# A change to a kernel

A Trainium2 kernel in Tile. Each change is traced through the code before it is run; then its result is given, and at the end why.

## The inputs

From the reference program:

~~~python
D_MODEL = 1024
BATCH = 1
SEQ = 1024
DEPTH = 1
D_MIX = D_MODEL
SB_HEADS = 8
SB_HEAD_DIM = 64
D_SB = SB_HEADS * SB_HEAD_DIM
D_RG = D_MIX - D_SB
RG_BLOCKS = 8
RG_BLOCK_DIM = D_RG // RG_BLOCKS
CONV_WIDTH = 4
RG_C = 8.0
D_IN_PROJ = 3 * D_SB + 2 * D_RG
Q_BLOCK = 128
PEER_HEADS = 8
PEER_N_KEYS = 128
PEER_N_EXPERTS = PEER_N_KEYS * PEER_N_KEYS
PEER_D_KEY = 256
PEER_HALF = PEER_D_KEY // 2
PEER_TOPK = 16
TOKEN_CHUNK = 128
EPS = 1e-6
kernel_name = "hymba_stickbreak_rglru_peer"
_drawn_inputs = setup_inputs
def setup_inputs(seed: int = 0) -> dict:
    key = jax.random.key(seed)
    ks = jax.random.split(key, 24)
    f32 = jnp.float32
    def nrm(k, shape, scale):
        return jax.random.normal(k, shape, f32) * scale
    def gain(k, shape):
        return 1.0 + 0.02 * jax.random.normal(k, shape, f32)
    u_a = jax.random.uniform(ks[11], (DEPTH, D_RG), f32, 0.9, 0.999)
    a_base = u_a ** (1.0 / RG_C)
    rg_lambda = jnp.log(a_base) - jnp.log1p(-a_base)
    return {
        "x": jax.random.normal(ks[0], (BATCH, SEQ, D_MODEL), f32),
        "norm_mix": gain(ks[1], (DEPTH, D_MODEL)),
        "w_in": nrm(ks[2], (DEPTH, D_MODEL, D_IN_PROJ), D_MODEL ** -0.5),
        "q_norm": gain(ks[3], (DEPTH, SB_HEAD_DIM)),
        "k_norm": gain(ks[4], (DEPTH, SB_HEAD_DIM)),
        "conv_w": nrm(ks[5], (DEPTH, CONV_WIDTH, D_RG), CONV_WIDTH ** -0.5),
        "conv_b": nrm(ks[6], (DEPTH, D_RG), 0.01),
        "rg_w_a": nrm(ks[7], (DEPTH, RG_BLOCKS, RG_BLOCK_DIM, RG_BLOCK_DIM), RG_BLOCK_DIM ** -0.5),
        "rg_b_a": nrm(ks[8], (DEPTH, D_RG), 0.01),
        "rg_w_x": nrm(ks[9], (DEPTH, RG_BLOCKS, RG_BLOCK_DIM, RG_BLOCK_DIM), RG_BLOCK_DIM ** -0.5),
        "rg_b_x": nrm(ks[10], (DEPTH, D_RG), 0.01),
        "rg_lambda": rg_lambda,
        "out_norm_sb": gain(ks[12], (DEPTH, D_SB)),
        "out_norm_rg": gain(ks[13], (DEPTH, D_RG)),
        "w_out": nrm(ks[14], (DEPTH, D_MIX, D_MODEL), D_MIX ** -0.5),
        "norm_ffn": gain(ks[15], (DEPTH, D_MODEL)),
        "peer_w_query": nrm(ks[16], (DEPTH, D_MODEL, PEER_HEADS, PEER_D_KEY), D_MODEL ** -0.5),
        "peer_sub_keys": nrm(ks[17], (DEPTH, PEER_HEADS, 2, PEER_N_KEYS, PEER_HALF), PEER_HALF ** -0.5),
        "peer_u": nrm(ks[18], (DEPTH, PEER_N_EXPERTS, D_MODEL), D_MODEL ** -0.5),
        "peer_v": nrm(ks[19], (DEPTH, PEER_N_EXPERTS, D_MODEL), PEER_HEADS ** -0.5),
    }
def setup_inputs(seed=0):
    import zlib
    import numpy as np
    out = dict(_drawn_inputs(seed))
    spreads = {}
    factors = {'q_norm': 4.887,
     'k_norm': 5.635,
     'rg_b_a': 24.264,
     'rg_b_x': 8.0,
     'out_norm_sb': 10.563,
     'out_norm_rg': 10.247,
     'norm_ffn': 10.064}
    for name, (base, spread) in spreads.items():
        noise = np.random.default_rng([zlib.crc32(name.encode()), seed]).standard_normal(out[name].shape)
        drawn = base * np.exp(spread * noise) if base else spread * noise
        out[name] = __import__('jax').numpy.asarray(drawn.astype(out[name].dtype))
    for name, factor in factors.items():
        out[name] = (out[name] * factor).astype(out[name].dtype)
    return out
~~~

## The kernel

This version passes the check below.

~~~python
from contextlib import ExitStack
import concourse.bass as bass
import concourse.tile as tile
from concourse import mybir
from concourse._compat import with_exitstack
F32 = mybir.dt.float32
F32R = mybir.dt.float32r
BF16 = mybir.dt.bfloat16
I32 = mybir.dt.int32
U32 = mybir.dt.uint32
AF = mybir.ActivationFunctionType
OP = mybir.AluOpType
AX = mybir.AxisListType
PSUM = bass.MemoryType.PSUM
P = 128
S = 1024
D = 1024
DK = D // P
H = 8
HD = 64
EPS = 1e-6
NEG = -3.0e38
TOPK = 16
NSLOT = 128
NT = S // P
NA = 6
NBUF = 6
NDT = 4
TB = 32
GE = 4
V_GMIX, V_QG, V_KG, V_CW, V_CB, V_BA, V_BX, V_LAM = 0, 8, 9, 10, 26, 30, 34, 38
N_VEC = 42
@with_exitstack
def layer(ctx, tc, x, w_in, w_out, w_q, vecs, rows, rga, rgx, skT, eu, ev, euT, out,
          groups=((0, 1, 2, 3), (4, 5, 6, 7)), dbg=None):
    nc = tc.nc
    dbg = dbg or {}
    cp = ctx.enter_context(tc.tile_pool(name="consts", bufs=1, side="left"))
    gat = ctx.enter_context(tc.tile_pool(name="gat", bufs=1, side="left"))
    actp = ctx.enter_context(tc.tile_pool(name="actp", bufs=1, side="left"))
    wp = ExitStack()
    pp = ExitStack()
    wk = wp.enter_context(tc.tile_pool(name="wk", bufs=1, side="right"))
    sp_ = ExitStack()
    keep = sp_.enter_context(tc.tile_pool(name="keep", bufs=1, side="right"))
    vec = cp.tile([P, N_VEC], F32, name="vec")
    nc.sync.dma_start(vec, vecs)
    sb_row = cp.tile([P, 512], F32, name="sb_row")
    nc.sync.dma_start(sb_row, rows[0:1, D:D + 512].to_broadcast([P, 512]))
    rg_g = cp.tile([P, 4], F32, name="rg_g")
    nc.sync.dma_start(rg_g, rows[0, D + 512:D + 1024].rearrange("(k p) -> p k", p=P))
    wab = []
    for nm, src in (("wa", rga), ("wx", rgx)):
        w = cp.tile([P, 4, P], F32, name=nm)
        nc.vector.memset(w, 0.0)
        for s in range(2):
            nc.sync.dma_start(w[s * 64:(s + 1) * 64, :, s * 64:(s + 1) * 64], src[s * 64:(s + 1) * 64])
        wab.append(w)
    ji = cp.tile([P, P], I32, name="ji")
    nc.gpsimd.iota(ji, pattern=[[1, P]], base=0, channel_multiplier=-1)
    ident = cp.tile([P, P], F32, name="ident")
    nc.vector.tensor_scalar(ident, ji, 0.0, None, op0=OP.is_equal)
    ident_b = cp.tile([P, P], BF16, name="ident_b")
    nc.vector.tensor_scalar(ident_b, ji, 0.0, None, op0=OP.is_equal)
    cmask = cp.tile([P, P], BF16, name="cmask")
    nc.vector.tensor_scalar(cmask, ji, 0.0, -1.0e30, op0=OP.is_ge, op1=OP.mult)
    ones = cp.tile([P, P], F32, name="ones")
    nc.vector.memset(ones, 1.0)
    zero = cp.tile([P, 1], F32, name="zero")
    nc.vector.memset(zero, 0.0)
    eps = cp.tile([P, 1], F32, name="eps")
    nc.vector.memset(eps, EPS)
    i16 = cp.tile([P, 16], BF16, name="i16")
    ii16 = cp.tile([P, 16], I32, name="ii16")
    nc.gpsimd.iota(ii16, pattern=[[1, 16]], base=0, channel_multiplier=0)
    nc.vector.tensor_copy(i16, ii16)
    iof = cp.tile([P, P], F32, name="iof")
    ioi = cp.tile([P, P], I32, name="ioi")
    nc.gpsimd.iota(ioi, pattern=[[1, P]], base=0, channel_multiplier=0)
    nc.vector.tensor_copy(iof, ioi)
    qkg = cp.tile([P, 2], F32, name="qkg")
    nc.vector.tensor_scalar(qkg[:, 0:1], vec[:, V_QG:V_QG + 1], 0.125, None, op0=OP.mult)
    nc.vector.tensor_copy(qkg[:, 1:2], vec[:, V_KG:V_KG + 1])
    lam = vec[:, V_LAM:V_LAM + 4]
    sp = cp.tile([P, 4, 4], F32, name="sp")
    nc.scalar.activation(sp[:, 0], lam, AF.Abs)
    nc.scalar.activation(sp[:, 1], sp[:, 0], AF.Exp, scale=-1.0)
    nc.scalar.activation(sp[:, 2], sp[:, 1], AF.Ln, bias=ones[:, 0:1])
    nc.vector.tensor_scalar(sp[:, 3], lam, -1.0, 0.0, op0=OP.mult, op1=OP.max)
    cs = cp.tile([P, 2, 4], F32, name="cs")
    nc.vector.tensor_tensor(cs[:, 1], sp[:, 2], sp[:, 3], op=OP.add)
    nc.vector.tensor_scalar(cs[:, 0], cs[:, 1], -8.0, None, op0=OP.mult)
    nc.vector.tensor_scalar(cs[:, 1], cs[:, 1], 8.0, None, op0=OP.mult)
    kT = keep.tile([P, 4, S], F32, name="kT")
    vt = keep.tile([P, NT, 512], F32, name="vt")
    xr_tail = keep.tile([P, 4, 3], F32, name="xr_tail")
    nc.vector.memset(xr_tail, 0.0)
    hs_tail = keep.tile([P, 4, 1], F32, name="hs_tail")
    nc.vector.memset(hs_tail, 0.0)
    ps = pp.enter_context(tc.tile_pool(name="ps", bufs=1, space=PSUM))
    gw = sp_.enter_context(tc.tile_pool(name="gw", bufs=1, side="right"))
    stream = sp_.enter_context(tc.tile_pool(name="stream", bufs=1, side="right"))
    dr = ctx.enter_context(tc.tile_pool(name="dr", bufs=1, space=bass.MemoryType.DRAM))
    x1d = [dr.tile([P, D], F32, name=f"x1d{i}") for i in range(NT)]
    h2d = [dr.tile([P, D], F32, name=f"h2d{i}") for i in range(NT)]
    def bank(name, tag="mm", bufs=4):
        return ps.tile([P, 512], F32, tag=tag, name=name, bufs=bufs)
    def big(name, cols=D, dtype=F32):
        return wk.tile([P, cols], dtype, tag="A", name=name, bufs=NA)
    def half(name, cols=512):
        return wk.tile([P, cols], F32, tag="B", name=name, bufs=NBUF)
    def split(hi, lo, src):
        nc.scalar.activation(hi, src, AF.Copy)
        nc.vector.tensor_tensor(lo, src, hi.bitcast(F32), op=OP.subtract)
    def stream_w(w, c0, nc_, k0, nk, name):
        raw = stream.tile([P, nk, nc_], F32, tag="wraw", name=name + "r", bufs=2)
        nc.sync.dma_start(raw, w[k0 * P:(k0 + nk) * P, c0:c0 + nc_].rearrange("(k p) n -> p k n", p=P))
        hi = stream.tile([P, nk, nc_], F32R, tag="whi", name=name + "h", bufs=2)
        lo = stream.tile([P, nk, nc_], F32R, tag="wlo", name=name + "l", bufs=2)
        split(hi, lo, raw)
        return hi, lo
    def rstd_of(ss, n):
        nc.scalar.activation(ss, ss, AF.Sqrt, scale=1.0 / n, bias=eps[:ss.shape[0], 0:1])
        nc.vector.reciprocal(ss, ss)
    def mm3(dst, a, b, first=True, last=True):
        n = len(a)
        i = 0
        for u, v in ((1, 0), (0, 1), (0, 0)):
            for k in range(n):
                nc.tensor.matmul(dst, a[k][u], b[k][v], start=first and i == 0, stop=last and i == 3 * n - 1)
                i += 1
    def tokens_mm(act, tiles_n, w, c0, name):
        acc = [bank(name) for _ in range(tiles_n)]
        for q in range(2):
            wh, wl = stream_w(w, c0, 256, 4 * q, 4, name)
            wr = [(wh[:, k, :], wl[:, k, :]) for k in range(4)]
            for i in range(tiles_n):
                al = [(act[0][:, 4 * q + k, i * P:(i + 1) * P], act[1][:, 4 * q + k, i * P:(i + 1) * P]) for k in range(4)]
                mm3(acc[i][:, :256], al, wr, first=q == 0, last=q == 1)
        return acc
    def chans_mm(act, T, w, c0, name):
        wh, wl = stream_w(w, c0, P, 0, DK, name)
        dst = bank(name)
        mm3(dst[:, :T], [(wh[:, k, :], wl[:, k, :]) for k in range(DK)],
            [(act[0][:, k, :], act[1][:, k, :]) for k in range(DK)])
        return dst
    def norm_T(xt, row, act, t, k0, nk, h):
        n = nk * P
        ss = wk.tile([P, 1], F32, tag="ss", name="ss", bufs=6)
        sq = big("sq")
        nc.scalar.activation(sq[:, :n], xt, AF.Square, accum_out=ss)
        rstd_of(ss, n)
        nc.vector.scalar_tensor_tensor(h, xt, ss, row, op0=OP.mult, op1=OP.mult)
        for c in range(nk // 4):
            pt = ps.tile([P, 4, P], F32, tag="tp", name="pt", bufs=2)
            for k in range(4):
                nc.tensor.transpose(pt[:, k, :], h[:, (4 * c + k) * P:(4 * c + k + 1) * P], ident)
            d = slice(k0 + 4 * c, k0 + 4 * c + 4)
            split(act[0][:, d, t * P:(t + 1) * P], act[1][:, d, t * P:(t + 1) * P], pt)
    topk_out = {}
    def group(g, tiles):
        n = len(tiles)
        T = n * P
        t0 = tiles[0] * P
        act = [actp.tile([P, DK, T], F32R, tag=f"act{i}", name=f"act{i}") for i in range(2)]
        org = gw.tile([P, 4, T], F32, name="org")
        qT = gw.tile([P, 4, T], F32, name="qT")
        mix_row = big("mix_row")
        nc.sync.dma_start(mix_row, rows[0:1, 2 * D:3 * D].to_broadcast([P, D]))
        for i, tl in enumerate(tiles):
            xt = big("xt")
            nc.sync.dma_start(xt, x[tl * P:(tl + 1) * P, :])
            norm_T(xt, mix_row, act, i, 0, 8, big("hrow"))
        for c in (2, 3, 0, 1, 4, 5):
            isv, isk, cc = c >= 4, c // 2 == 1, c % 2
            acc = tokens_mm(act, n, w_in, c * 256, "pq")
            if isv:
                for i, tl in enumerate(tiles):
                    nc.scalar.activation(vt[:, tl, cc * 256:(cc + 1) * 256], acc[i][:, :256], AF.Copy)
                continue
            st = wk.tile([P, n * 4], F32, tag="qkst", name="qkst", bufs=2)
            raw = big("qkraw").rearrange("p (a c) -> p a c", c=256)
            for i in range(n):
                sq = half("qksq")
                nc.scalar.activation(sq[:, :256], acc[i][:, :256], AF.Square)
                nc.scalar.activation(raw[:, i, :], acc[i][:, :256], AF.Copy)
                nc.vector.tensor_reduce(st[:, 4 * i:4 * i + 4], sq[:, :256].rearrange("p (h d) -> p h d", d=HD), axis=AX.X, op=OP.add)
            rstd_of(st, HD)
            rv = raw[:, :n, :].rearrange("p a (h d) -> p (a h) d", d=HD)
            nc.vector.tensor_tensor(rv, rv, st[:, :, None].to_broadcast([P, n * 4, HD]), op=OP.mult)
            dst, off = (kT, t0) if isk else (qT, 0)
            for i in range(n):
                pt = ps.tile([P, 4, P], F32, tag="tp", name="pt", bufs=2)
                for k in range(2):
                    nc.tensor.transpose(pt[:, k, :], raw[:, i, k * P:(k + 1) * P], ident)
                nc.scalar.activation(dst[:, 2 * cc:2 * cc + 2, off + i * P:off + (i + 1) * P], pt[:, 0:2, :], AF.Copy,
                                     scale=qkg[:, int(isk):int(isk) + 1])
        for e in range(4):
            px = chans_mm(act, T, w_in, 1536 + e * P, "px")
            xrg = wk.tile([P, 3 + T], F32, tag="xrg", name="xrg", bufs=2)
            nc.vector.tensor_copy(xrg[:, 0:3], xr_tail[:, e, :])
            nc.scalar.activation(xrg[:, 3:], px[:, :T], AF.Copy)
            nc.vector.tensor_copy(xr_tail[:, e, :], xrg[:, T:T + 3])
            pg = chans_mm(act, T, w_in, 2048 + e * P, "pg")
            gg = half("gg")
            nc.scalar.activation(gg[:, :T], pg[:, :T], AF.Gelu_apprx_tanh)
            xc = half("xc")[:, :T]
            nc.vector.tensor_scalar(xc, xrg[:, 0:T], vec[:, V_CW + 4 * e:V_CW + 4 * e + 1], vec[:, V_CB + e:V_CB + e + 1],
                                    op0=OP.mult, op1=OP.add)
            for j in range(1, 4):
                nc.vector.scalar_tensor_tensor(xc, xrg[:, j:j + T], vec[:, V_CW + 4 * e + j:V_CW + 4 * e + j + 1], xc,
                                               op0=OP.mult, op1=OP.add)
            gates = []
            for wgt, vb, nm in ((wab[0], V_BA, "r"), (wab[1], V_BX, "i")):
                pa = bank("pa")
                nc.tensor.matmul(pa[:, :T], wgt[:, e, :], xc, start=True, stop=True)
                gt = half("gate" + nm)[:, :T]
                nc.scalar.activation(gt, pa[:, :T], AF.Sigmoid, bias=vec[:, vb + e:vb + e + 1])
                gates.append(gt)
            r, ig = gates
            th = half("th")[:, :T]
            nc.scalar.activation(th, r, AF.Tanh, scale=cs[:, 1, e:e + 1])
            a = half("a")[:, :T]
            nc.scalar.activation(a, r, AF.Exp, scale=cs[:, 0, e:e + 1])
            nc.scalar.activation(r, a, AF.Square)
            nc.vector.scalar_tensor_tensor(th, r, 1.0, th, op0=OP.add, op1=OP.mult)
            nc.scalar.activation(th, th, AF.Sqrt)
            nc.vector.tensor_tensor(ig, ig, xc, op=OP.mult)
            nc.vector.tensor_tensor(ig, ig, th, op=OP.mult)
            nc.vector.tensor_tensor_scan(xc, a, ig, hs_tail[:, e, :], op0=OP.mult, op1=OP.add)
            nc.vector.tensor_copy(hs_tail[:, e, :], xc[:, T - 1:T])
            nc.vector.tensor_tensor(org[:, e, :], xc, gg[:, :T], op=OP.mult)
        for i, tl in enumerate(tiles):
            N = (tl + 1) * P
            osb = half("osb")
            for h in range(H):
                pr, pp = h // 2, slice((h % 2) * HD, (h % 2) * HD + HD)
                be, om, pc = big("be"), big("om"), big("pc")
                for c0 in range(0, N, 512):
                    w = min(512, N - c0)
                    z = bank("z")
                    diag = c0 + w == N
                    nc.tensor.matmul(z[:, :w], qT[pp, pr, i * P:(i + 1) * P], kT[pp, pr, c0:c0 + w], start=True, stop=not diag)
                    if diag:
                        nc.tensor.matmul(z[:, w - P:w], ident_b, cmask, start=False, stop=True)
                    nc.scalar.activation(be[:, c0:c0 + w], z[:, :w], AF.Sigmoid)
                    nc.scalar.activation(om[:, c0:c0 + w], z[:, :w], AF.Sigmoid, scale=-1.0)
                nc.vector.memset(pc[:, N - 1:N], 1.0)
                nc.vector.tensor_tensor_scan(pc[:, N - 2::-1], om[:, N - 1:0:-1], zero.to_broadcast([P, N - 1]), 1.0,
                                             op0=OP.mult, op1=OP.add)
                nc.vector.tensor_tensor(be[:, :N], be[:, :N], pc[:, :N], op=OP.mult)
                wT = big("wT").rearrange("p (j q) -> p j q", q=P)
                for j0 in range(0, tl + 1, 4):
                    m = min(4, tl + 1 - j0)
                    pt = ps.tile([P, 4, P], F32, tag="tp", name="pt", bufs=2)
                    for j in range(m):
                        nc.tensor.transpose(pt[:, j, :], be[:, (j0 + j) * P:(j0 + j + 1) * P], ident)
                    nc.scalar.activation(wT[:, j0:j0 + m, :], pt[:, :m, :], AF.Copy)
                po = bank("po", "po", 2)
                for j in range(tl + 1):
                    nc.tensor.matmul(po[:, :HD], wT[:, j, :], vt[:, j, h * HD:(h + 1) * HD], start=j == 0, stop=j == tl)
                nc.scalar.activation(osb[:, h * HD:(h + 1) * HD], po[:, :HD], AF.Copy)
            norm_T(osb, sb_row, act, i, 0, 4, osb)
        pn = bank("pn")
        for e in range(4):
            sq = half("rsq")[:, :T]
            nc.scalar.activation(sq, org[:, e, :], AF.Square)
            nc.tensor.matmul(pn[:, :T], ones, sq, start=e == 0, stop=e == 3)
        rr = half("rr")[:, :T]
        nc.scalar.activation(rr, pn[:, :T], AF.Sqrt, scale=1.0 / 512, bias=eps[:, 0:1])
        nc.vector.reciprocal(rr, rr)
        for e in range(4):
            nc.vector.scalar_tensor_tensor(org[:, e, :], org[:, e, :], rg_g[:, e:e + 1], rr, op0=OP.mult, op1=OP.mult)
            split(act[0][:, 4 + e, :], act[1][:, 4 + e, :], org[:, e, :])
        x1 = []
        for i, tl in enumerate(tiles):
            t = big("x1")
            nc.sync.dma_start(t, x[tl * P:(tl + 1) * P, :])
            x1.append(t)
        for c in range(4):
            acc = tokens_mm(act, n, w_out, c * 256, "pm")
            for i in range(n):
                d = x1[i][:, c * 256:(c + 1) * 256]
                nc.vector.tensor_tensor(d, acc[i][:, :256], d, op=OP.add)
        ffn_row = big("ffn_row")
        nc.sync.dma_start(ffn_row, rows[0:1, 0:D].to_broadcast([P, D]))
        for i, tl in enumerate(tiles):
            nc.sync.dma_start(x1d[tl], x1[i])
            h2 = big("h2")
            norm_T(x1[i], ffn_row, act, i, 0, 8, h2)
            nc.sync.dma_start(h2d[tl], h2)
        tv = [wk.tile([P, 16, 16], F32, tag="tv", name="tv", bufs=n) for _ in range(n)]
        ti = [wk.tile([P, 16, 16], U32, tag="ti", name="ti", bufs=n) for _ in range(n)]
        for hp in range(16):
            pq = chans_mm(act, T, w_q, hp * P, "pqq")
            qq = half("qq")
            nc.scalar.activation(qq[:, :T], pq[:, :T], AF.Copy)
            skh = wk.tile([P, P], F32, tag="skh", name="skh", bufs=2)
            nc.sync.dma_start(skh, skT[:, hp, :])
            sc = bank("sc")
            for i in range(n):
                nc.tensor.matmul(sc[:, i * P:(i + 1) * P], qq[:, i * P:(i + 1) * P], skh, start=True, stop=True)
            ssb = half("ssb")
            nc.scalar.activation(ssb[:, :T], sc[:, :T], AF.Copy)
            for i in range(n):
                sx = ssb[:, i * P:(i + 1) * P]
                for r in range(2):
                    v8 = tv[i][:, hp, 8 * r:8 * r + 8]
                    nc.vector.max(v8, sx)
                    nc.vector.max_index(ti[i][:, hp, 8 * r:8 * r + 8], v8, sx)
                    if r == 0:
                        nc.vector.match_replace(sx, v8, sx, NEG)
        for i, tl in enumerate(tiles):
            ca = big("cand")[:, :640].rearrange("p (h a b) -> p h a b", h=8, a=10)
            nc.vector.memset(ca, NEG)
            s1, s2 = tv[i][:, 0::2, :], tv[i][:, 1::2, :]
            def outer(dst, a0, na, nb):
                sh = [P, 8, na, nb]
                if na == 1:
                    nc.vector.tensor_tensor(dst, s1[:, :, a0:a0 + 1].to_broadcast([P, 8, nb]), s2[:, :, 0:nb], op=OP.add)
                elif nb == 1:
                    nc.vector.tensor_tensor(dst, s1[:, :, a0:a0 + na], s2[:, :, 0:1].to_broadcast([P, 8, na]), op=OP.add)
                else:
                    nc.vector.tensor_tensor(dst, s1[:, :, a0:a0 + na, None].to_broadcast(sh), s2[:, :, None, 0:nb].to_broadcast(sh), op=OP.add)
            outer(ca[:, :, 0:2, :].rearrange("p h a b -> p h (a b)"), 0, 1, 16)
            outer(ca[:, :, 2, :], 1, 1, 8)
            outer(ca[:, :, 3, 0:5], 2, 1, 5)
            outer(ca[:, :, 4, 0:4], 3, 1, 4)
            outer(ca[:, :, 5, 0:3], 4, 1, 3)
            outer(ca[:, :, 6:9, 0:2], 5, 3, 2)
            outer(ca[:, :, 9, :], 8, 8, 1)
            bv = wk.tile([P, 8, 16], F32, tag="bv", name="bv", bufs=2)
            bi = wk.tile([P, 8, 16], U32, tag="bi", name="bi", bufs=2)
            for h in range(8):
                cx = ca[:, h].rearrange("p a b -> p (a b)")
                for r in range(2):
                    v8 = bv[:, h, 8 * r:8 * r + 8]
                    nc.vector.max(v8, cx)
                    nc.vector.max_index(bi[:, h, 8 * r:8 * r + 8], v8, cx)
                    if r == 0:
                        nc.vector.match_replace(cx, v8, cx, NEG)
            ri = wk.tile([P, 2, 8, 16], I32, tag="ri", name="ri", bufs=1)
            bii = bi.bitcast(I32)
            nc.vector.tensor_scalar(ri[:, 0], bii, 3, None, op0=OP.logical_shift_right)
            nc.vector.tensor_scalar(ri[:, 1], bii, 7, None, op0=OP.bitwise_and)
            fr = big("fr").rearrange("p (s h k) -> p s h k", s=8, h=8)
            nc.vector.tensor_scalar(fr[:, 0], ri[:, 0], -1.0, 0.0, op0=OP.add, op1=OP.max)
            nc.vector.scalar_tensor_tensor(fr[:, 1], ri[:, 0], 9.0, ri[:, 1], op0=OP.is_equal, op1=OP.mult)
            nc.vector.tensor_scalar(fr[:, 2], ri[:, 0], 1.0, 8.0, op0=OP.is_equal, op1=OP.mult)
            nc.vector.tensor_tensor(fr[:, 3], ri[:, 1], fr[:, 1], op=OP.subtract)
            ab = wk.tile([P, 2, 8, 16], BF16, tag="ab", name="ab", bufs=1)
            nc.vector.tensor_tensor(ab[:, 0], fr[:, 0], fr[:, 1], op=OP.add)
            nc.vector.tensor_tensor(ab[:, 1], fr[:, 2], fr[:, 3], op=OP.add)
            tb = wk.tile([P, 8, 2, 16], BF16, tag="tb", name="tb", bufs=1)
            nc.vector.tensor_copy(tb, ti[i].rearrange("p (h s) k -> p h s k", s=2))
            ij = gat.tile([P, 2, 8, 16], F32, tag="ij", name="ij", bufs=n)
            for s in range(2):
                oh = big("oh", 2048, BF16).rearrange("p (h a b) -> p h a b", h=8, a=16)
                sh = [P, 8, 16, 16]
                nc.vector.tensor_tensor(oh.rearrange("p h a b -> p (h a) b"), ab[:, s].rearrange("p h k -> p (h k)")[:, :, None].to_broadcast([P, 128, 16]),
                                        i16[:, None, :].to_broadcast([P, 128, 16]), op=OP.is_equal)
                nc.vector.tensor_tensor(oh, oh, tb[:, :, s, None, :].to_broadcast(sh), op=OP.mult)
                nc.vector.tensor_reduce(ij[:, s].rearrange("p h k -> p (h k)"), oh.rearrange("p h a b -> p (h a) b"), axis=AX.X, op=OP.add)
            idx = gat.tile([P, NSLOT], I32, tag="idx", name="idx", bufs=NT)
            nc.vector.scalar_tensor_tensor(idx, ij[:, 0].rearrange("p h k -> p (h k)"), 128.0, ij[:, 1].rearrange("p h k -> p (h k)"),
                                           op0=OP.mult, op1=OP.add)
            gtl = gat.tile([P, 8, 16], F32, tag="g", name="g", bufs=NT)
            nc.vector.tensor_tensor(gtl, bv, bv[:, :, 0:1].to_broadcast([P, 8, 16]), op=OP.subtract)
            nc.scalar.activation(gtl, gtl, AF.Exp)
            gs = wk.tile([P, 8], F32, tag="gs", name="gs", bufs=2)
            nc.vector.tensor_reduce(gs, gtl, axis=AX.X, op=OP.add)
            nc.vector.reciprocal(gs, gs)
            nc.vector.tensor_tensor(gtl, gtl, gs[:, :, None].to_broadcast([P, 8, 16]), op=OP.mult)
            topk_out[tl] = (idx, gtl, ij)
            if "x1" in dbg:
                nc.sync.dma_start(dbg["x1"][tl * P:(tl + 1) * P, :], x1[i])
                nc.sync.dma_start(dbg["idx"][tl * P:(tl + 1) * P, :], idx)
                nc.sync.dma_start(dbg["g"][tl * P:(tl + 1) * P, :], gtl.rearrange("p h k -> p (h k)"))
        return act
    NB = 16
    def gather_tile(tl, pools):
        idx, gtl, _ = topk_out[tl]
        gf = gtl.rearrange("p h k -> p (h k)")
        y = pools[-1].tile([P, D], F32, tag="y", name="y", bufs=1)
        nc.sync.dma_start(y, x1d[tl])
        h2 = pools[-1].tile([P, D], F32, tag="h2", name="h2", bufs=1)
        nc.sync.dma_start(h2, h2d[tl])
        for b in range(NSLOT // NB):
            sl = slice(b * NB, (b + 1) * NB)
            dots = gat.tile([P, NB], F32, tag="dots", name="dots", bufs=3)
            for s in range(b * NB, (b + 1) * NB):
                u = pools[s % len(pools)].tile([P, D], F32, tag="u", name="u", bufs=2)
                nc.gpsimd.indirect_dma_start(out=u, out_offset=None, in_=eu, in_offset=bass.IndirectOffsetOnAxis(ap=idx[:, s:s + 1], axis=0))
                nc.vector.scalar_tensor_tensor(u, u, 1.0, h2, op0=OP.mult, op1=OP.mult, accum_out=dots[:, s - b * NB:s - b * NB + 1])
            nc.scalar.activation(dots, dots, AF.Gelu_apprx_tanh)
            nc.vector.tensor_tensor(dots, dots, gf[:, sl], op=OP.mult)
            for s in range(b * NB, (b + 1) * NB):
                v = pools[s % len(pools)].tile([P, D], F32, tag="v", name="v", bufs=2)
                nc.gpsimd.indirect_dma_start(out=v, out_offset=None, in_=ev, in_offset=bass.IndirectOffsetOnAxis(ap=idx[:, s:s + 1], axis=0))
                nc.vector.scalar_tensor_tensor(y, v, dots[:, s - b * NB:s - b * NB + 1], y, op0=OP.mult, op1=OP.add)
        nc.sync.dma_start(out[tl * P:(tl + 1) * P, :], y)
    dense = groups[-1]
    ND = len(dense) * P
    NBLK = ND // TB
    gd = [dr.tile([P, P, TB], F32, name=f"gd{b}") for b in range(NBLK)]
    def gates(i, tl, gp):
        idx, gtl, ij = topk_out[tl]
        tr = gp.tile([P, 3, P], F32, tag="tr", name="tr", bufs=2)
        pt = ps.tile([P, 4, P], F32, tag="tp", name="pt", bufs=2)
        for k, src in enumerate((ij[:, 0], ij[:, 1], gtl)):
            nc.tensor.transpose(pt[:, k, :], src.rearrange("p h k -> p (h k)"), ident)
        nc.scalar.activation(tr, pt[:, 0:3, :], AF.Copy)
        for b in range(P // TB):
            gs = gp.tile([P, P, TB], F32, tag="gs", name="gs", bufs=2)
            for t4 in range(0, TB, 4):
                pg = bank("pgt")
                for t in range(4):
                    tk = b * TB + t4 + t
                    oa = gp.tile([P, P], F32, tag="oa", name="oa", bufs=4)
                    ob = gp.tile([P, P], F32, tag="ob", name="ob", bufs=4)
                    nc.vector.tensor_scalar(oa, iof, tr[:, 0, tk:tk + 1], tr[:, 2, tk:tk + 1], op0=OP.is_equal, op1=OP.mult)
                    nc.vector.tensor_scalar(ob, iof, tr[:, 1, tk:tk + 1], None, op0=OP.is_equal)
                    nc.tensor.matmul(pg[:, t * P:(t + 1) * P], ob, oa, start=True, stop=True)
                nc.scalar.activation(gs[:, :, t4:t4 + 4].rearrange("p i t -> p t i"), pg.rearrange("p (t i) -> p t i", t=4), AF.Copy)
            nc.sync.dma_start(gd[i * (P // TB) + b], gs)
    def dense_experts(act):
        dp = ctx.enter_context(tc.tile_pool(name="dp", bufs=1, side="right"))
        pd = ctx.enter_context(tc.tile_pool(name="pd", bufs=1, space=PSUM))
        hk = [(act[0][:, k, :], act[1][:, k, :]) for k in range(DK)]
        nt = len(dense)
        quads = [(t, d) for d in range(2) for t in range(nt)]
        held, rot = quads[:6], quads[6:]
        acc = {q: pd.tile([P, 512], F32, name=f"acc{q[0]}_{q[1]}") for q in held}
        yr = {q: dp.tile([P, 512], F32, name=f"yr{q[0]}_{q[1]}") for q in rot}
        wts, vs = {}, {}
        def vprod(dst, e, q, first, last):
            t, d = q
            wl = tuple(x[:, t * P:(t + 1) * P] for x in wts[e])
            mm3(dst, [wl], [vs[e][d]], first=first, last=last)
        for e in range(P):
            if e % GE == 0:
                gt = dp.tile([P, NBLK, GE, TB], F32, tag="gt", name="gt", bufs=2)
                for b in range(NBLK):
                    nc.sync.dma_start(gt[:, b], gd[b][:, e:e + GE, :])
            ur = dp.tile([P, DK, P], F32, tag="raw", name="ur", bufs=3)
            nc.sync.dma_start(ur, euT[e])
            uh = dp.tile([P, DK, P], F32R, tag="uh", name="uh", bufs=2)
            ul = dp.tile([P, DK, P], F32R, tag="ul", name="ul", bufs=2)
            split(uh, ul, ur)
            vr = dp.tile([P, D], F32, tag="raw", name="vr", bufs=3)
            nc.sync.dma_start(vr, ev[e * P:(e + 1) * P, :])
            vs[e] = []
            for d in range(2):
                vh = dp.tile([P, 512], F32R, tag=f"vh{d}", name="vh", bufs=(2, GE + 1)[d])
                vl = dp.tile([P, 512], F32R, tag=f"vl{d}", name="vl", bufs=(2, GE + 1)[d])
                split(vh, vl, vr[:, d * 512:(d + 1) * 512])
                vs[e].append((vh, vl))
            sp = pd.tile([P, 512], F32, tag="s", name="s")
            mm3(sp[:, :ND], [(uh[:, k, :], ul[:, k, :]) for k in range(DK)], hk)
            ga = dp.tile([P, ND], F32, tag="ga", name="ga", bufs=2)
            nc.scalar.activation(ga, sp[:, :ND], AF.Gelu_apprx_tanh)
            nc.vector.tensor_tensor(ga.rearrange("p (b t) -> p b t", t=TB), ga.rearrange("p (b t) -> p b t", t=TB), gt[:, :, e % GE, :], op=OP.mult)
            wh = dp.tile([P, ND], F32R, tag="wh", name="wh", bufs=GE + 1)
            wl = dp.tile([P, ND], F32R, tag="wl", name="wl", bufs=GE + 1)
            split(wh, wl, ga)
            wts[e] = (wh, wl)
            for q in held:
                vprod(acc[q], e, q, e == 0, e == P - 1)
            if e % GE == GE - 1:
                for q in rot:
                    pr = pd.tile([P, 512], F32, tag="rot", name="rot")
                    for f in range(e - GE + 1, e + 1):
                        vprod(pr, f, q, f == e - GE + 1, f == e)
                    if e == GE - 1:
                        nc.vector.tensor_copy(yr[q], pr)
                    else:
                        nc.vector.tensor_tensor(yr[q], yr[q], pr, op=OP.add)
        for t, d in quads:
            xo = dp.tile([P, 512], F32, tag="ga", name="xo", bufs=2)
            tl = dense[t]
            nc.sync.dma_start(xo, x1d[tl][:, d * 512:(d + 1) * 512])
            nc.vector.tensor_tensor(xo, xo, acc[t, d] if (t, d) in acc else yr[t, d], op=OP.add)
            nc.sync.dma_start(out[tl * P:(tl + 1) * P, d * 512:(d + 1) * 512], xo)
    for g, tiles in enumerate(groups):
        act = group(g, tiles)
    if dbg:
        sp_.close()
        wp.close()
        pp.close()
        return
    sp_.close()
    gp = wp.enter_context(tc.tile_pool(name="gp", bufs=1, side="right"))
    for i, tl in enumerate(dense):
        gates(i, tl, gp)
    wp.close()
    pp.close()
    gat2 = ctx.enter_context(tc.tile_pool(name="gat2", bufs=1, side="right"))
    dense_experts(act)
    for tiles in groups[:-1]:
        for tl in tiles:
            gather_tile(tl, [gat] if tl == 0 else [gat, gat2])
_OUTS = [((1, 1024, 1024), 'float32')]
def layouts(inputs):
    import numpy as np
    a = {k: np.asarray(v) for k, v in inputs.items()}
    def ch(v):
        return np.reshape(v, (-1, P)).T
    cw = a["conv_w"][0].reshape(4, 4, P).transpose(2, 1, 0).reshape(P, 16)
    vecs = np.concatenate([
        ch(a["norm_mix"][0]), np.tile(a["q_norm"][0], 2)[:, None], np.tile(a["k_norm"][0], 2)[:, None], cw,
        ch(a["conv_b"][0]), ch(a["rg_b_a"][0]), ch(a["rg_b_x"][0]), ch(a["rg_lambda"][0])], axis=1)
    rows = np.concatenate([a["norm_ffn"][0], a["out_norm_sb"][0], a["out_norm_rg"][0], a["norm_mix"][0]])[None]
    def blocks(w):
        return w.reshape(4, 2, 64, 64).transpose(1, 2, 0, 3).reshape(P, 4, 64)
    return {
        "x": a["x"][0], "w_in": a["w_in"][0], "w_out": a["w_out"][0], "w_q": a["peer_w_query"][0].reshape(D, 2048),
        "vecs": vecs, "rows": rows, "rga": blocks(a["rg_w_a"][0]), "rgx": blocks(a["rg_w_x"][0]),
        "skT": a["peer_sub_keys"][0].reshape(16, P, P).transpose(2, 0, 1),
        "eu": a["peer_u"][0], "ev": a["peer_v"][0],
        "euT": a["peer_u"][0].reshape(P, P, DK, P).transpose(0, 3, 2, 1),
    }
def kernel(**inputs):
    import numpy as np
    import concourse.bacc as _bacc
    from concourse.bass_utils import run_bass_kernel_spmd as _run
    nc = _bacc.Bacc("TRN2", target_bir_lowering=False, num_devices=1)
    arrays, args = {}, {}
    for name, v in layouts(inputs).items():
        v = np.ascontiguousarray(v)
        arrays[f"in_{name}_dram"] = v
        args[name] = nc.dram_tensor(f"in_{name}_dram", v.shape, mybir.dt.from_np(v.dtype), kind="ExternalInput").ap()
    o = nc.dram_tensor("out_0_dram", (S, D), F32, kind="ExternalOutput").ap()
    with tile.TileContext(nc) as tc:
        layer(tc, **args, out=o)
    r = _run(nc, [arrays], core_ids=[0])
    return r.results[0]["out_0_dram"].reshape(_OUTS[0][0])
~~~

## The check

Each version is built for the chip and then run in the instruction-level simulator with its race detector on. The run must end, and the outputs must be finite and agree with the reference within bounds. A version can fail by a data race, a semaphore race, a deadlock, NaN or inf, wrong values, a read of memory that it has not written, or a refusal by the build. The simulator fills memory that was never written with NaN and refuses most reads of bytes that still belong to an earlier tile. Tile gives a tile its slot at its first write; tiles of one tag take their slots in the order in which the code first writes them, while other ready work may be reordered; a deadlock over slots is found when the kernel is built.

## Change 1, to the kernel above

~~~diff
--- before.py
+++ after.py
@@ -8,6 +8,7 @@
 BF16 = mybir.dt.bfloat16
 I32 = mybir.dt.int32
 U32 = mybir.dt.uint32
+U16 = mybir.dt.uint16
 AF = mybir.ActivationFunctionType
 OP = mybir.AluOpType
 AX = mybir.AxisListType
@@ -25,6 +26,7 @@
 NT = S // P
 NA = 6
 NBUF = 6
+UV = 6
 NDT = 4
 TB = 32
 GE = 4
@@ -32,7 +34,7 @@
 N_VEC = 42
 @with_exitstack
 def layer(ctx, tc, x, w_in, w_out, w_q, vecs, rows, rga, rgx, skT, eu, ev, euT, out,
-          groups=((0, 1, 2, 3), (4, 5, 6, 7)), dbg=None):
+          groups=((0,), (1, 2, 3), (4, 5, 6, 7)), dbg=None):
     nc = tc.nc
     dbg = dbg or {}
     cp = ctx.enter_context(tc.tile_pool(name="consts", bufs=1, side="left"))
@@ -56,7 +58,7 @@
         for s in range(2):
             nc.sync.dma_start(w[s * 64:(s + 1) * 64, :, s * 64:(s + 1) * 64], src[s * 64:(s + 1) * 64])
         wab.append(w)
-    ji = cp.tile([P, P], I32, name="ji")
+    ji = wk.tile([P, P], I32, tag="A", name="ji", bufs=NA)
     nc.gpsimd.iota(ji, pattern=[[1, P]], base=0, channel_multiplier=-1)
     ident = cp.tile([P, P], F32, name="ident")
     nc.vector.tensor_scalar(ident, ji, 0.0, None, op0=OP.is_equal)
@@ -75,9 +77,11 @@
     nc.gpsimd.iota(ii16, pattern=[[1, 16]], base=0, channel_multiplier=0)
     nc.vector.tensor_copy(i16, ii16)
     iof = cp.tile([P, P], F32, name="iof")
-    ioi = cp.tile([P, P], I32, name="ioi")
+    ioi = wk.tile([P, P], I32, tag="A", name="ioi", bufs=NA)
     nc.gpsimd.iota(ioi, pattern=[[1, P]], base=0, channel_multiplier=0)
     nc.vector.tensor_copy(iof, ioi)
+    nof = cp.tile([P, P], F32, name="nof")
+    nc.vector.tensor_scalar(nof, iof, -1.0, None, op0=OP.mult)
     qkg = cp.tile([P, 2], F32, name="qkg")
     nc.vector.tensor_scalar(qkg[:, 0:1], vec[:, V_QG:V_QG + 1], 0.125, None, op0=OP.mult)
     nc.vector.tensor_copy(qkg[:, 1:2], vec[:, V_KG:V_KG + 1])
@@ -112,9 +116,11 @@
     def split(hi, lo, src):
         nc.scalar.activation(hi, src, AF.Copy)
         nc.vector.tensor_tensor(lo, src, hi.bitcast(F32), op=OP.subtract)
-    def stream_w(w, c0, nc_, k0, nk, name):
+    def stream_w(w, c0, nc_, k0, nk, exact, name):
         raw = stream.tile([P, nk, nc_], F32, tag="wraw", name=name + "r", bufs=2)
         nc.sync.dma_start(raw, w[k0 * P:(k0 + nk) * P, c0:c0 + nc_].rearrange("(k p) n -> p k n", p=P))
+        if exact:
+            return (raw,)
         hi = stream.tile([P, nk, nc_], F32R, tag="whi", name=name + "h", bufs=2)
         lo = stream.tile([P, nk, nc_], F32R, tag="wlo", name=name + "l", bufs=2)
         split(hi, lo, raw)
@@ -122,28 +128,35 @@
     def rstd_of(ss, n):
         nc.scalar.activation(ss, ss, AF.Sqrt, scale=1.0 / n, bias=eps[:ss.shape[0], 0:1])
         nc.vector.reciprocal(ss, ss)
-    def mm3(dst, a, b, first=True, last=True):
+    def mm(dst, a, b, first=True, last=True):
         n = len(a)
+        terms = ((0, 0),) if len(a[0]) == 1 else ((1, 0), (0, 1), (0, 0))
         i = 0
-        for u, v in ((1, 0), (0, 1), (0, 0)):
+        for u, v in terms:
             for k in range(n):
-                nc.tensor.matmul(dst, a[k][u], b[k][v], start=first and i == 0, stop=last and i == 3 * n - 1)
+                nc.tensor.matmul(dst, a[k][u], b[k][v], start=first and i == 0, stop=last and i == len(terms) * n - 1)
                 i += 1
+    def cut(parts, k, sl=slice(None)):
+        return tuple(x[:, k, sl] for x in parts)
     def tokens_mm(act, tiles_n, w, c0, name):
         acc = [bank(name) for _ in range(tiles_n)]
         for q in range(2):
-            wh, wl = stream_w(w, c0, 256, 4 * q, 4, name)
-            wr = [(wh[:, k, :], wl[:, k, :]) for k in range(4)]
+            wp = stream_w(w, c0, 256, 4 * q, 4, len(act) == 1, name)
             for i in range(tiles_n):
-                al = [(act[0][:, 4 * q + k, i * P:(i + 1) * P], act[1][:, 4 * q + k, i * P:(i + 1) * P]) for k in range(4)]
-                mm3(acc[i][:, :256], al, wr, first=q == 0, last=q == 1)
+                mm(acc[i][:, :256], [cut(act, 4 * q + k, slice(i * P, (i + 1) * P)) for k in range(4)],
+                   [cut(wp, k) for k in range(4)], first=q == 0, last=q == 1)
         return acc
     def chans_mm(act, T, w, c0, name):
-        wh, wl = stream_w(w, c0, P, 0, DK, name)
+        wp = stream_w(w, c0, P, 0, DK, len(act) == 1, name)
         dst = bank(name)
-        mm3(dst[:, :T], [(wh[:, k, :], wl[:, k, :]) for k in range(DK)],
-            [(act[0][:, k, :], act[1][:, k, :]) for k in range(DK)])
+        mm(dst[:, :T], [cut(wp, k) for k in range(DK)], [cut(act, k) for k in range(DK)])
         return dst
+    def put(act, k0, nk, t0, t1, src):
+        d = [x[:, k0:k0 + nk, t0:t1] for x in act]
+        if len(d) == 1:
+            nc.scalar.activation(d[0], src, AF.Copy)
+        else:
+            split(d[0], d[1], src)
     def norm_T(xt, row, act, t, k0, nk, h):
         n = nk * P
         ss = wk.tile([P, 1], F32, tag="ss", name="ss", bufs=6)
@@ -155,22 +168,26 @@
             pt = ps.tile([P, 4, P], F32, tag="tp", name="pt", bufs=2)
             for k in range(4):
                 nc.tensor.transpose(pt[:, k, :], h[:, (4 * c + k) * P:(4 * c + k + 1) * P], ident)
-            d = slice(k0 + 4 * c, k0 + 4 * c + 4)
-            split(act[0][:, d, t * P:(t + 1) * P], act[1][:, d, t * P:(t + 1) * P], pt)
-    topk_out = {}
+            put(act, k0 + 4 * c, 4, t * P, (t + 1) * P, pt)
+    topk_out, acts = {}, {}
     def group(g, tiles):
         n = len(tiles)
         T = n * P
         t0 = tiles[0] * P
-        act = [actp.tile([P, DK, T], F32R, tag=f"act{i}", name=f"act{i}") for i in range(2)]
-        org = gw.tile([P, 4, T], F32, name="org")
-        qT = gw.tile([P, 4, T], F32, name="qT")
+        if n == 1:
+            act = [actp.tile([P, DK, T], F32, tag="act0", name="act0")]
+        else:
+            act = [actp.tile([P, DK, T], F32R, tag=f"act{i}", name=f"act{i}") for i in range(2)]
+        acts[g] = act
+        org = gw.tile([P, 4, T], F32, tag="org", name="org")
+        qT = gw.tile([P, 4, T], F32, tag="qT", name="qT")
         mix_row = big("mix_row")
         nc.sync.dma_start(mix_row, rows[0:1, 2 * D:3 * D].to_broadcast([P, D]))
         for i, tl in enumerate(tiles):
             xt = big("xt")
             nc.sync.dma_start(xt, x[tl * P:(tl + 1) * P, :])
             norm_T(xt, mix_row, act, i, 0, 8, big("hrow"))
+        yield
         for c in (2, 3, 0, 1, 4, 5):
             isv, isk, cc = c >= 4, c // 2 == 1, c % 2
             acc = tokens_mm(act, n, w_in, c * 256, "pq")
@@ -197,13 +214,11 @@
                                      scale=qkg[:, int(isk):int(isk) + 1])
         for e in range(4):
             px = chans_mm(act, T, w_in, 1536 + e * P, "px")
-            xrg = wk.tile([P, 3 + T], F32, tag="xrg", name="xrg", bufs=2)
+            xrg = wk.tile([P, 3 + T], F32, tag="xrg", name="xrg", bufs=1)
             nc.vector.tensor_copy(xrg[:, 0:3], xr_tail[:, e, :])
             nc.scalar.activation(xrg[:, 3:], px[:, :T], AF.Copy)
             nc.vector.tensor_copy(xr_tail[:, e, :], xrg[:, T:T + 3])
             pg = chans_mm(act, T, w_in, 2048 + e * P, "pg")
-            gg = half("gg")
-            nc.scalar.activation(gg[:, :T], pg[:, :T], AF.Gelu_apprx_tanh)
             xc = half("xc")[:, :T]
             nc.vector.tensor_scalar(xc, xrg[:, 0:T], vec[:, V_CW + 4 * e:V_CW + 4 * e + 1], vec[:, V_CB + e:V_CB + e + 1],
                                     op0=OP.mult, op1=OP.add)
@@ -217,25 +232,25 @@
                 gt = half("gate" + nm)[:, :T]
                 nc.scalar.activation(gt, pa[:, :T], AF.Sigmoid, bias=vec[:, vb + e:vb + e + 1])
                 gates.append(gt)
-            r, ig = gates
+            a, ig = gates
             th = half("th")[:, :T]
-            nc.scalar.activation(th, r, AF.Tanh, scale=cs[:, 1, e:e + 1])
-            a = half("a")[:, :T]
-            nc.scalar.activation(a, r, AF.Exp, scale=cs[:, 0, e:e + 1])
-            nc.scalar.activation(r, a, AF.Square)
-            nc.vector.scalar_tensor_tensor(th, r, 1.0, th, op0=OP.add, op1=OP.mult)
+            nc.scalar.activation(th, a, AF.Tanh, scale=cs[:, 1, e:e + 1])
+            nc.vector.tensor_tensor(ig, ig, xc, op=OP.mult)
+            nc.scalar.activation(a, a, AF.Exp, scale=cs[:, 0, e:e + 1])
+            nc.scalar.activation(xc, a, AF.Square)
+            nc.vector.scalar_tensor_tensor(th, xc, 1.0, th, op0=OP.add, op1=OP.mult)
             nc.scalar.activation(th, th, AF.Sqrt)
-            nc.vector.tensor_tensor(ig, ig, xc, op=OP.mult)
             nc.vector.tensor_tensor(ig, ig, th, op=OP.mult)
             nc.vector.tensor_tensor_scan(xc, a, ig, hs_tail[:, e, :], op0=OP.mult, op1=OP.add)
             nc.vector.tensor_copy(hs_tail[:, e, :], xc[:, T - 1:T])
-            nc.vector.tensor_tensor(org[:, e, :], xc, gg[:, :T], op=OP.mult)
+            nc.scalar.activation(th, pg[:, :T], AF.Gelu_apprx_tanh)
+            nc.vector.tensor_tensor(org[:, e, :], xc, th, op=OP.mult)
         for i, tl in enumerate(tiles):
             N = (tl + 1) * P
             osb = half("osb")
             for h in range(H):
                 pr, pp = h // 2, slice((h % 2) * HD, (h % 2) * HD + HD)
-                be, om, pc = big("be"), big("om"), big("pc")
+                be, om = big("be"), big("om")
                 for c0 in range(0, N, 512):
                     w = min(512, N - c0)
                     z = bank("z")
@@ -245,10 +260,9 @@
                         nc.tensor.matmul(z[:, w - P:w], ident_b, cmask, start=False, stop=True)
                     nc.scalar.activation(be[:, c0:c0 + w], z[:, :w], AF.Sigmoid)
                     nc.scalar.activation(om[:, c0:c0 + w], z[:, :w], AF.Sigmoid, scale=-1.0)
-                nc.vector.memset(pc[:, N - 1:N], 1.0)
-                nc.vector.tensor_tensor_scan(pc[:, N - 2::-1], om[:, N - 1:0:-1], zero.to_broadcast([P, N - 1]), 1.0,
+                nc.vector.tensor_tensor_scan(om[:, N - 1:0:-1], om[:, N - 1:0:-1], zero.to_broadcast([P, N - 1]), 1.0,
                                              op0=OP.mult, op1=OP.add)
-                nc.vector.tensor_tensor(be[:, :N], be[:, :N], pc[:, :N], op=OP.mult)
+                nc.vector.tensor_tensor(be[:, :N - 1], be[:, :N - 1], om[:, 1:N], op=OP.mult)
                 wT = big("wT").rearrange("p (j q) -> p j q", q=P)
                 for j0 in range(0, tl + 1, 4):
                     m = min(4, tl + 1 - j0)
@@ -271,7 +285,7 @@
         nc.vector.reciprocal(rr, rr)
         for e in range(4):
             nc.vector.scalar_tensor_tensor(org[:, e, :], org[:, e, :], rg_g[:, e:e + 1], rr, op0=OP.mult, op1=OP.mult)
-            split(act[0][:, 4 + e, :], act[1][:, 4 + e, :], org[:, e, :])
+            put(act, 4 + e, 1, 0, T, org[:, e:e + 1, :])
         x1 = []
         for i, tl in enumerate(tiles):
             t = big("x1")
@@ -289,8 +303,8 @@
             h2 = big("h2")
             norm_T(x1[i], ffn_row, act, i, 0, 8, h2)
             nc.sync.dma_start(h2d[tl], h2)
-        tv = [wk.tile([P, 16, 16], F32, tag="tv", name="tv", bufs=n) for _ in range(n)]
-        ti = [wk.tile([P, 16, 16], U32, tag="ti", name="ti", bufs=n) for _ in range(n)]
+        tv = [wk.tile([P, 16, 16], F32, tag="tv", name="tv", bufs=4) for _ in range(n)]
+        ti = [wk.tile([P, 16, 16], U16, tag="ti", name="ti", bufs=4) for _ in range(n)]
         for hp in range(16):
             pq = chans_mm(act, T, w_q, hp * P, "pqq")
             qq = half("qq")
@@ -310,6 +324,7 @@
                     nc.vector.max_index(ti[i][:, hp, 8 * r:8 * r + 8], v8, sx)
                     if r == 0:
                         nc.vector.match_replace(sx, v8, sx, NEG)
+        yield
         for i, tl in enumerate(tiles):
             ca = big("cand")[:, :640].rearrange("p (h a b) -> p h a b", h=8, a=10)
             nc.vector.memset(ca, NEG)
@@ -329,8 +344,8 @@
             outer(ca[:, :, 5, 0:3], 4, 1, 3)
             outer(ca[:, :, 6:9, 0:2], 5, 3, 2)
             outer(ca[:, :, 9, :], 8, 8, 1)
-            bv = wk.tile([P, 8, 16], F32, tag="bv", name="bv", bufs=2)
-            bi = wk.tile([P, 8, 16], U32, tag="bi", name="bi", bufs=2)
+            bv = wk.tile([P, 8, 16], F32, tag="bv", name="bv", bufs=1)
+            bi = wk.tile([P, 8, 16], U32, tag="bi", name="bi", bufs=1)
             for h in range(8):
                 cx = ca[:, h].rearrange("p a b -> p (a b)")
                 for r in range(2):
@@ -353,7 +368,10 @@
             nc.vector.tensor_tensor(ab[:, 1], fr[:, 2], fr[:, 3], op=OP.add)
             tb = wk.tile([P, 8, 2, 16], BF16, tag="tb", name="tb", bufs=1)
             nc.vector.tensor_copy(tb, ti[i].rearrange("p (h s) k -> p h s k", s=2))
-            ij = gat.tile([P, 2, 8, 16], F32, tag="ij", name="ij", bufs=n)
+            if tl in groups[-1]:
+                ij = gat.tile([P, 2, 8, 16], F32, tag="ij", name="ij", bufs=NDT)
+            else:
+                ij = wk.tile([P, 2, 8, 16], F32, tag="ijw", name="ijw", bufs=1)
             for s in range(2):
                 oh = big("oh", 2048, BF16).rearrange("p (h a b) -> p h a b", h=8, a=16)
                 sh = [P, 8, 16, 16]
@@ -376,7 +394,6 @@
                 nc.sync.dma_start(dbg["x1"][tl * P:(tl + 1) * P, :], x1[i])
                 nc.sync.dma_start(dbg["idx"][tl * P:(tl + 1) * P, :], idx)
                 nc.sync.dma_start(dbg["g"][tl * P:(tl + 1) * P, :], gtl.rearrange("p h k -> p (h k)"))
-        return act
     NB = 16
     def gather_tile(tl, pools):
         idx, gtl, _ = topk_out[tl]
@@ -389,13 +406,13 @@
             sl = slice(b * NB, (b + 1) * NB)
             dots = gat.tile([P, NB], F32, tag="dots", name="dots", bufs=3)
             for s in range(b * NB, (b + 1) * NB):
-                u = pools[s % len(pools)].tile([P, D], F32, tag="u", name="u", bufs=2)
+                u = pools[s % len(pools)].tile([P, D], F32, tag="uv", name="u", bufs=UV if pools[s % len(pools)] is gat else 3)
                 nc.gpsimd.indirect_dma_start(out=u, out_offset=None, in_=eu, in_offset=bass.IndirectOffsetOnAxis(ap=idx[:, s:s + 1], axis=0))
                 nc.vector.scalar_tensor_tensor(u, u, 1.0, h2, op0=OP.mult, op1=OP.mult, accum_out=dots[:, s - b * NB:s - b * NB + 1])
             nc.scalar.activation(dots, dots, AF.Gelu_apprx_tanh)
             nc.vector.tensor_tensor(dots, dots, gf[:, sl], op=OP.mult)
             for s in range(b * NB, (b + 1) * NB):
-                v = pools[s % len(pools)].tile([P, D], F32, tag="v", name="v", bufs=2)
+                v = pools[s % len(pools)].tile([P, D], F32, tag="uv", name="v", bufs=UV if pools[s % len(pools)] is gat else 3)
                 nc.gpsimd.indirect_dma_start(out=v, out_offset=None, in_=ev, in_offset=bass.IndirectOffsetOnAxis(ap=idx[:, s:s + 1], axis=0))
                 nc.vector.scalar_tensor_tensor(y, v, dots[:, s - b * NB:s - b * NB + 1], y, op0=OP.mult, op1=OP.add)
         nc.sync.dma_start(out[tl * P:(tl + 1) * P, :], y)
@@ -419,7 +436,11 @@
                     oa = gp.tile([P, P], F32, tag="oa", name="oa", bufs=4)
                     ob = gp.tile([P, P], F32, tag="ob", name="ob", bufs=4)
                     nc.vector.tensor_scalar(oa, iof, tr[:, 0, tk:tk + 1], tr[:, 2, tk:tk + 1], op0=OP.is_equal, op1=OP.mult)
-                    nc.vector.tensor_scalar(ob, iof, tr[:, 1, tk:tk + 1], None, op0=OP.is_equal)
+                    if t % 2:
+                        nc.vector.tensor_scalar(ob, iof, tr[:, 1, tk:tk + 1], None, op0=OP.is_equal)
+                    else:
+                        nc.scalar.activation(ob, nof, AF.Abs, bias=tr[:, 1, tk:tk + 1])
+                        nc.scalar.activation(ob, ob, AF.Relu, bias=ones[:, 0:1], scale=-1.0)
                     nc.tensor.matmul(pg[:, t * P:(t + 1) * P], ob, oa, start=True, stop=True)
                 nc.scalar.activation(gs[:, :, t4:t4 + 4].rearrange("p i t -> p t i"), pg.rearrange("p (t i) -> p t i", t=4), AF.Copy)
             nc.sync.dma_start(gd[i * (P // TB) + b], gs)
@@ -436,7 +457,7 @@
         def vprod(dst, e, q, first, last):
             t, d = q
             wl = tuple(x[:, t * P:(t + 1) * P] for x in wts[e])
-            mm3(dst, [wl], [vs[e][d]], first=first, last=last)
+            mm(dst, [wl], [vs[e][d]], first=first, last=last)
         for e in range(P):
             if e % GE == 0:
                 gt = dp.tile([P, NBLK, GE, TB], F32, tag="gt", name="gt", bufs=2)
@@ -456,7 +477,7 @@
                 split(vh, vl, vr[:, d * 512:(d + 1) * 512])
                 vs[e].append((vh, vl))
             sp = pd.tile([P, 512], F32, tag="s", name="s")
-            mm3(sp[:, :ND], [(uh[:, k, :], ul[:, k, :]) for k in range(DK)], hk)
+            mm(sp[:, :ND], [(uh[:, k, :], ul[:, k, :]) for k in range(DK)], hk)
             ga = dp.tile([P, ND], F32, tag="ga", name="ga", bufs=2)
             nc.scalar.activation(ga, sp[:, :ND], AF.Gelu_apprx_tanh)
             nc.vector.tensor_tensor(ga.rearrange("p (b t) -> p b t", t=TB), ga.rearrange("p (b t) -> p b t", t=TB), gt[:, :, e % GE, :], op=OP.mult)
@@ -481,8 +502,15 @@
             nc.sync.dma_start(xo, x1d[tl][:, d * 512:(d + 1) * 512])
             nc.vector.tensor_tensor(xo, xo, acc[t, d] if (t, d) in acc else yr[t, d], op=OP.add)
             nc.sync.dma_start(out[tl * P:(tl + 1) * P, d * 512:(d + 1) * 512], xo)
+    late = None
     for g, tiles in enumerate(groups):
-        act = group(g, tiles)
+        stages = group(g, tiles)
+        next(stages)
+        if late:
+            next(late, None)
+        next(stages)
+        late = stages
+    next(late, None)
     if dbg:
         sp_.close()
         wp.close()
@@ -495,7 +523,7 @@
     wp.close()
     pp.close()
     gat2 = ctx.enter_context(tc.tile_pool(name="gat2", bufs=1, side="right"))
-    dense_experts(act)
+    dense_experts(acts[len(groups) - 1])
     for tiles in groups[:-1]:
         for tl in tiles:
             gather_tile(tl, [gat] if tl == 0 else [gat, gat2])
~~~

### Trace

1. The diff in order.
- `U16` and `UV = 6` are added; `groups` becomes `((0,), (1, 2, 3), (4, 5, 6, 7))`, so T = 128, 384, 512.
- `ji` and `ioi` move into `wk` tag "A"; `nof` is new in `consts`.
- `stream_w` takes `exact`; `mm3` becomes `mm` with one or three terms; `cut` and `put` are new.
- `group` becomes a generator with two yields; `acts` is added; `act` is one F32 tile when n = 1; `org` and `qT` get tags.
- RG loop: `xrg` bufs 2 to 1; `gg`, `r` and the separate `a` go away; `pg` is read late.
- Attention: `pc` is dropped and the scan is in place in `om`.
- `tv`/`ti` bufs 4, `ti` U16; `bv`/`bi` bufs 1; `ij` in `wk` tag "ijw" for groups other than the last.
- Gather: `u` and `v` share tag "uv", 6 slots in `gat`, 3 in `gat2`.
- `gates`: half the `ob` tiles come from two activations.
- The driver interleaves the generators; `dense_experts` gets `acts[len(groups) - 1]`.

2. `ji` and `ioi`. Both are written by `nc.gpsimd.iota` before any reader, at 512 B in a 4096 B slot. `ji` is last read by `cmask`, `ioi` by `iof`, both in the constants section. `nof` reads `iof` after it is written. Later "A" tiles get those slots only after release.

3. Exact path, n = 1. `len(act) == 1` makes `stream_w` return `(raw,)`, and `cut(wp, k)` gives 1-tuples. `terms = ((0, 0),)`, so with n = 4 in `tokens_mm`, `start` holds at q = 0, i = 0, and `stop` at q = 1, i = 3. Both operands are F32. For three terms, `len(terms) * n - 1` equals the old `3 * n - 1`. The local `wp` in `tokens_mm` and `chans_mm` is function scope; does it hide the ExitStack? Only inside those helpers, which never close it.

4. `put`. From `norm_T`, the destination is `[P, 4, 128]` and `pt` is `[P, 4, P]`. From the RG part, `put(act, 4 + e, 1, 0, T, org[:, e:e + 1, :])` has `[P, 1, T]` on both sides. Every one of the eight k-blocks is written before `w_out` reads: 0..3 from `osb`, 4..7 from `org`.

5. Generator order. Group 0: norm, then up to the second yield. Group 1: norm, `next(late, None)` finishes group 0's selection, then group 1's body. Does group 1's norm overwrite `act0` early? Group 0's last `act` read is `chans_mm(act, T, w_q, ...)`, before its second yield, so the new tile's first write follows in code. The final `next(late, None)` finishes group 2 before `sp_.close()`. The late part reads `tv`, `ti` and `x1` (only under `dbg`). `tv` has 4 slots, and group 1's three are first written after group 0's last read. The last `act` has no successor, so `dense_experts` finds both halves.

6. Tag "A", 6 slots. The worst moment is n = 4: four `x1`, `ffn_row`, then `sq`; `h2` is first written after `sq` is done with, so the slot returns. Group g+1's norm holds `mix_row`, `xt` and one of `sq`/`hrow`, with no `x1` alive. Attention needs `be`, `om`, `wT`. The late part holds `cand`, then `fr`, then `oh`. No cycle follows.

7. RG loop values. `th = tanh(8·sp·r)` reads `a` while it still holds r; `ig *= xc` comes before `xc` is overwritten; `a = exp(-8·sp·r)`; `xc = a²`; `th = (a²+1)·th`; sqrt; `ig *= th`; the scan writes `xc`. This equals sqrt(1-a²) times the gated input. Tile orders the Vector and Scalar accesses of the shared tiles. The Gelu overwrites `th` after `ig`'s product has read it, and `org` uses it.

8. PSUM in that loop. `pg` is held until the end. "mm" has 4 banks: px, pg, pa, pa. At e+1, `px` takes a released bank; the release of `pg` depends only on Gelu and `th`, neither on a later bank. `xrg` with one slot: its next write waits for the conv reads and the `xr_tail` copy, which need nothing of e+1. No deadlock.

9. In-place scan. Position j in N-1..1 gets the product of om[j..N-1], formerly pc[j-1]. `be[:, :N - 1] * om[:, 1:N]` gives be[j]·pc[j], and column N-1 keeps its factor 1. For N = 128 there are 127 elements, matching `zero.to_broadcast([P, N - 1])`. Could the overlap be harmful? The skill page on VectorE warns of partial overlap in 2-port modes; here input and output are the same elements in the same order, and the op has two tensor inputs, so each element is read before it is replaced.

10. `ti` in U16. `max_index` writes eight 2-byte indices, 0..127, into SBUF. `tb` copies them to BF16, exact below 256. Whether the builder takes a U16 index output is not printed; the Trainium skill does not say. `bi` stays U32 for its `bitcast(I32)`.

11. `ijw`. `topk_out` keeps the tile, but `gather_tile` unpacks it as `_`, and only `gates` over `dense` reads `ij`, where `tl in groups[-1]` put it in `gat` with 4 slots. Its last read, into `idx`, precedes the next tile's write.

12. `gates`. `Abs(nof + bias)` is |tr - i| for whole numbers, then `Relu(1 - that)` is 1 at equality and 0 elsewhere. The transposed indices were already compared with `is_equal`. The bias is an F32 `[P, 1]`, and all operands are SBUF.

13. Gather tags. Per batch, sixteen `u` then sixteen `v` take "uv" slots in code order; each is freed by its own Vector op. The dots are complete before the `v` products. `bufs` is constant per pool, 6 and 3.

14. Space while all right pools are open, in bytes per partition, rounded to 32.
- `consts`: 9216.
- `gat`: ij 4096, idx 4096, g 4096, y and h2 8192, uv 24576, dots 192: 45248.
- `actp`: 32768.
- `wk`: A 24576, B 12288, ss 192, qkst 128, xrg 2080, tv 4096, ti 2048, skh 1024, bv 512, bi 512, ri 1024, ab 512, tb 512, gs 64, ijw 1024: 50592.
- `keep`: 32864; `gw`: 16384; `stream`: 24576.

The total is 211648. The skill page on SBUF gives about 208 KiB usable, leaving about 1,200. It fits, narrowly.

15. Space in the dense phase: left 87232, `gat2` 8192 + 12288 = 20480, `dp`: gt 16384, raw 12288, uh/ul 16384, vh/vl 28672, ga 4096, wh/wl 20480, yr 4096: 102400. The total is 210112, within about 208 KiB. In the `gates` phase `wk` plus about 39936 replaces keep, gw and stream, which is smaller.

16. Weighing. No race, stale read or value error was found. The riskiest new access is the in-place reversed scan of `om`, closed by `be[:, :N - 1], om[:, 1:N]`. The remaining doubts are the margin of about 1,200 bytes and the U16 index output, both build refusals if they fail. The forecast is a pass.

Verdict before the run: it passes the check (chance of passing: 83 in 100).

### Result

The version passed the check.

## Why change 1 passed

A near version deadlocked:

~~~text
DeadlockException: Deadlock detected!
Tile skh_848 (needed by I-849, InstDMACopy from kernel.py::315) is waiting for a slot of tag 'skh' (without tag= or offset=, a tile's tag is its name) of pool 'wk' (bufs=2); all of that tag's slots are held by skh_800, skh_824.
Tile xrg_444 (needed by I-445, InstTensorCopy from kernel.py::218) is waiting for a slot of tag 'xrg' (without tag= or offset=, a tile's tag is its name) of pool 'wk' (bufs=1); all of that tag's slots are held by xrg_391.
Tile a_370 (needed by I-371, InstActivation from kernel.py::241) is waiting for a slot of tag 'B' of pool 'wk' (bufs=5); all of that tag's slots are held by gatei_366, gater_362, gg_353, th_368, xc_355.
[cut]
~~~

From that version to this one (the hunks that bear on the fault; 3 others are left out):

~~~diff
--- before.py
+++ after.py
@@ -26,5 +26,5 @@
 NT = S // P
 NA = 6
-NBUF = 5
+NBUF = 6
 UV = 6
 NDT = 4
@@ -220,6 +220,4 @@
             nc.vector.tensor_copy(xr_tail[:, e, :], xrg[:, T:T + 3])
             pg = chans_mm(act, T, w_in, 2048 + e * P, "pg")
-            gg = half("gg")
-            nc.scalar.activation(gg[:, :T], pg[:, :T], AF.Gelu_apprx_tanh)
             xc = half("xc")[:, :T]
             nc.vector.tensor_scalar(xc, xrg[:, 0:T], vec[:, V_CW + 4 * e:V_CW + 4 * e + 1], vec[:, V_CB + e:V_CB + e + 1],
@@ -235,17 +233,17 @@
                 nc.scalar.activation(gt, pa[:, :T], AF.Sigmoid, bias=vec[:, vb + e:vb + e + 1])
                 gates.append(gt)
-            r, ig = gates
+            a, ig = gates
             th = half("th")[:, :T]
-            nc.scalar.activation(th, r, AF.Tanh, scale=cs[:, 1, e:e + 1])
-            a = half("a")[:, :T]
-            nc.scalar.activation(a, r, AF.Exp, scale=cs[:, 0, e:e + 1])
-            nc.scalar.activation(r, a, AF.Square)
-            nc.vector.scalar_tensor_tensor(th, r, 1.0, th, op0=OP.add, op1=OP.mult)
+            nc.scalar.activation(th, a, AF.Tanh, scale=cs[:, 1, e:e + 1])
+            nc.vector.tensor_tensor(ig, ig, xc, op=OP.mult)
+            nc.scalar.activation(a, a, AF.Exp, scale=cs[:, 0, e:e + 1])
+            nc.scalar.activation(xc, a, AF.Square)
+            nc.vector.scalar_tensor_tensor(th, xc, 1.0, th, op0=OP.add, op1=OP.mult)
             nc.scalar.activation(th, th, AF.Sqrt)
-            nc.vector.tensor_tensor(ig, ig, xc, op=OP.mult)
             nc.vector.tensor_tensor(ig, ig, th, op=OP.mult)
             nc.vector.tensor_tensor_scan(xc, a, ig, hs_tail[:, e, :], op0=OP.mult, op1=OP.add)
             nc.vector.tensor_copy(hs_tail[:, e, :], xc[:, T - 1:T])
-            nc.vector.tensor_tensor(org[:, e, :], xc, gg[:, :T], op=OP.mult)
+            nc.scalar.activation(th, pg[:, :T], AF.Gelu_apprx_tanh)
+            nc.vector.tensor_tensor(org[:, e, :], xc, th, op=OP.mult)
         for i, tl in enumerate(tiles):
             N = (tl + 1) * P
~~~

The easiest place to break was slot tag "B" in the RG loop. In the near version one trip needed six of those tiles at once: `gg`, `xc`, the two gates, `th` and `a`. Its pool had `NBUF = 5`. The message shows the five slots held by `gatei_366`, `gater_362`, `gg_353`, `th_368` and `xc_355`, with `a_370` waiting. None could be released first, since `nc.scalar.activation(r, a, AF.Square)`, the scan and the final product with `gg` all need `a` or what follows from it. The waits for `xrg_444` and `skh_848` are likely consequences.

Here a trip takes four "B" tiles: `xc`, two gates and `th`. `a, ig = gates` makes `a` the r-gate's own tile, and `nc.scalar.activation(a, a, AF.Exp, scale=cs[:, 0, e:e + 1])` rewrites it after the Tanh has read r. The Square goes into `xc`, which `ig` has already consumed. `nc.scalar.activation(th, pg[:, :T], AF.Gelu_apprx_tanh)` reuses `th` after its last use, so `gg` is gone; the gelu input waits in its PSUM bank instead. `NBUF = 6` leaves two spare.

The rule that a tile waits while its tag's slots are all held comes from the message.

On a chip. No chip run of this version is shown, and a pass in the simulator leaves that open.

The trace in hindsight. The forecast was right. Step 7 established that the reuse of `a`, `xc` and `th` keeps the values, and step 8 checked the banks and `xrg`. Neither counted tag "B", whose peak of four against six slots is what separates this version from the deadlocked one; step 6 counted only tag "A". The recounts of 211648 bytes, with about 1,200 left, and of 210112 bytes agree with the code. The result settles the open U16 index output of step 10, and the space doubt of step 14, as far as build and simulator go. Step 9's in-place scan rested partly on inference and also passed.

To carry over. When a change shares or removes work tiles of one tag, count the tiles of that tag alive together at the widest point of a loop trip against its `bufs`, and check that each reused tile's old value has had its last read.
